# A change to a kernel

A Trainium2 kernel in raw Bass. Each change is traced through the code before it is run; then its result is given, and at the end why.

## The inputs

From the reference program:

~~~python
D_MODEL = 1024
BATCH = 1
SEQ = 512
DEPTH = 1
DEC_BATCH = 8
DEC_SEQ = 8
PAST_LEN = 2048
PAGE_SIZE = 128
HEAD_DIM = 64
MIX_WIDTH = D_MODEL
A_WIDTH = MIX_WIDTH // 2
B_WIDTH = MIX_WIDTH - A_WIDTH
A_HEADS = A_WIDTH // HEAD_DIM
B_HEADS = B_WIDTH // (2 * HEAD_DIM)
B_VDIM = 2 * HEAD_DIM
DILATIONS = ((128, 1), (512, 4), (2048, 16))
WINDOW_MAX = 2048
BAND_BLOCK = 128
D_FF = ((8 * D_MODEL // 3 + 127) // 128) * 128
ROPE_THETA = 10000.0
LN_EPS = 1e-5
RMS_EPS = 1e-5
DEEPNORM_ALPHA = (2.0 * DEPTH) ** 0.25
DEEPNORM_BETA = (8.0 * DEPTH) ** -0.25
FFN_RES = 0.5
N_ADA = 9
QKV_SPLITS = (A_WIDTH, 2 * A_WIDTH, 3 * A_WIDTH,
              3 * A_WIDTH + 2 * B_HEADS * HEAD_DIM,
              3 * A_WIDTH + 4 * B_HEADS * HEAD_DIM)
QKV_WIDTH = 3 * A_WIDTH + 4 * B_HEADS * HEAD_DIM + B_HEADS * B_VDIM
kernel_name = "hybrid_dilated_diff_attn_decoder_step"
_drawn_inputs = setup_inputs
def setup_inputs(seed: int = 0) -> dict:
    key = jax.random.key(seed)
    ks = jax.random.split(key, 24)
    f32 = jnp.float32
    n_pages = PAST_LEN // PAGE_SIZE
    n_pool = (DEC_BATCH * n_pages * 5) // 4
    w_buf = min(WINDOW_MAX, PAST_LEN)
    def nrm(k, shape, scale=1.0):
        return jax.random.normal(k, shape, f32) * scale
    perm = jax.random.permutation(ks[8], n_pool)
    page_table = perm[: DEC_BATCH * n_pages].reshape(DEC_BATCH, n_pages).astype(jnp.int32)
    return {
        "x_prompt": nrm(ks[0], (BATCH, SEQ, D_MODEL)),
        "x_sample": nrm(ks[1], (DEC_BATCH, DEC_SEQ, D_MODEL)),
        "c_prompt": nrm(ks[2], (BATCH, D_MODEL)),
        "c_sample": nrm(ks[3], (DEC_BATCH, D_MODEL)),
        "cache_win_k": nrm(ks[4], (DEPTH, DEC_BATCH, w_buf, A_HEADS, HEAD_DIM)),
        "cache_win_v": nrm(ks[5], (DEPTH, DEC_BATCH, w_buf, A_HEADS, HEAD_DIM)),
        "cache_diff_k": nrm(ks[6], (DEPTH, n_pool, PAGE_SIZE, B_HEADS, 2, HEAD_DIM)),
        "cache_diff_v": nrm(ks[7], (DEPTH, n_pool, PAGE_SIZE, B_HEADS, B_VDIM)),
        "page_table": page_table,
        "ln_g": 1.0 + nrm(ks[9], (DEPTH, 3, D_MODEL), 0.02),
        "ln_b": nrm(ks[10], (DEPTH, 3, D_MODEL), 0.02),
        "w_ada": nrm(ks[11], (DEPTH, D_MODEL, N_ADA * D_MODEL), D_MODEL ** -0.5),
        "b_ada": nrm(ks[12], (DEPTH, N_ADA * D_MODEL), 0.02),
        "ffn1_w_in": nrm(ks[13], (DEPTH, D_MODEL, 2 * D_FF), D_MODEL ** -0.5),
        "ffn1_w_out": nrm(ks[14], (DEPTH, D_FF, D_MODEL), DEEPNORM_BETA * D_FF ** -0.5),
        "ffn2_w_in": nrm(ks[15], (DEPTH, D_MODEL, 2 * D_FF), D_MODEL ** -0.5),
        "ffn2_w_out": nrm(ks[16], (DEPTH, D_FF, D_MODEL), DEEPNORM_BETA * D_FF ** -0.5),
        "w_qkv": nrm(ks[17], (DEPTH, D_MODEL, QKV_WIDTH), D_MODEL ** -0.5),
        "w_o": nrm(ks[18], (DEPTH, MIX_WIDTH, D_MODEL), DEEPNORM_BETA * MIX_WIDTH ** -0.5),
        "diff_lambda": nrm(ks[19], (DEPTH, 4, HEAD_DIM), 0.1),
        "subln_g": 1.0 + nrm(ks[20], (DEPTH, B_VDIM), 0.02),
    }
def setup_inputs(seed=0):
    import zlib
    import numpy as np
    out = dict(_drawn_inputs(seed))
    spreads = {}
    factors = {'diff_lambda': 3.619, 'subln_g': 29.619, 'cache_win_k': 3.828, 'cache_win_v': 3.541}
    for name, (base, spread) in spreads.items():
        noise = np.random.default_rng([zlib.crc32(name.encode()), seed]).standard_normal(out[name].shape)
        drawn = base * np.exp(spread * noise) if base else spread * noise
        out[name] = __import__('jax').numpy.asarray(drawn.astype(out[name].dtype))
    for name, factor in factors.items():
        out[name] = (out[name] * factor).astype(out[name].dtype)
    return out
~~~

## The kernel

This version passes the check below. Parts that the changes do not touch are left out, as marked.

~~~python
import math
from contextlib import ExitStack
import concourse.bass as bass
import numpy as np
from concourse import mybir
F32 = mybir.dt.float32
F32R = mybir.dt.float32r
I32 = mybir.dt.int32
ALU = mybir.AluOpType
ACT = mybir.ActivationFunctionType
AX_X = mybir.AxisListType.X
ds = bass.ds
P = 128
D = 1024
DB = D // P
NPR = 512
PT_ = NPR // P
NB = 8
NS = 8
NSM = NB * NS
T = NPR + NSM
# ... lines 22 to 47 left out
A_CHUNKS = (4, 4, 2, 2)
B_CHUNKS = (4, 4, 4, 4)
# ... lines 50 to 81 left out
def build(nc, x_prompt, x_sample, c_prompt, c_sample, win_k, win_v, diff_k, diff_v, page_table, ln_g, ln_b,
# ... lines 83 to 85 left out
    with ExitStack() as ctx:
        sems = {}
        def sem(name):
            if name not in sems:
                sems[name] = ctx.enter_context(nc.semaphore(name))
            return sems[name]
# ... lines 92 to 101 left out
        one_v, _ = place("one_v", [P, P])
        modT, _ = place("modT", [P, NM, DB, NC_])
        colT, _ = place("colT", [P, 128])
        stat, _ = place("stat", [P, 64])
# ... lines 106 to 117 left out
        tmp, _ = place("tmp", [P, 4, T])
        hreg = at[0]
        hhi, _ = place("hhi", [P, DB, T], F32R)
        hlo, hend = place("hlo", [P, DB, T], F32R)
# ... lines 122 to 177 left out
        def kv(slot):
            return kv01[:, slot] if slot < 2 else kv23[:, slot - 2]
        ps = ctx.enter_context(nc.psum_tensor("ps", [P, 8, 512], F32))
        block = ctx.enter_context(nc.Block())
        def pairs(eng, n, body, tail=0, head=1):
# ... lines 183 to 189 left out
        class Weights:
            def __init__(self, name, chunks, width, before, run=0):
                self.chunks, self.width, self.before, self.base = chunks, width, before, run * chunks
                self.landed = [sem(f"{name}_landed{slot}") for slot in range(2)]
                self.hi, self.lo, self.used = sem(name + "_hi"), sem(name + "_lo"), sem(name + "_used")
# ... lines 195 to 197 left out
        wo = Weights("w_o", DB, DB * P, qkv)
        in3 = Weights("w_in", 2 * FB, DB * P, wo, run=1)
        out3 = Weights("w_out", 2 * DB, HB * P, in3, run=1)
        def load_chunk(ph, c, slot, src, nk):
            if not (isinstance(c, int) and c < 2):
                nc.sync.wait_ge(ph.lo, ph.base + c - 1)
            elif ph.before:
                nc.sync.wait_ge(ph.before.lo, ph.before.base + ph.before.chunks - 1 + c)
            dst = w32[:, slot, 0:ph.width].rearrange("p (k n) -> p k n", k=nk)
            nc.sync.dma_start(dst, src).then_inc(ph.landed[slot], 16)
        def split_hi(ph, c, slot):
            n = c // 2 * 16 if isinstance(c, int) else (c - slot) * 8
            nc.scalar.wait_ge(ph.landed[slot], 8 * ph.base + n + 16)
            if not (isinstance(c, int) and c < 2):
                nc.scalar.wait_ge(ph.used, ph.base + c - 1)
            elif ph.before:
                nc.scalar.wait_ge(ph.before.used, ph.before.base + ph.before.chunks - 1 + c)
            w = ph.width
            nc.scalar.activation(whi[:, slot, 0:w], w32[:, slot, 0:w], ACT.Copy).then_inc(ph.hi, 1)
        def split_lo(ph, c, slot):
            nc.vector.wait_ge(ph.hi, ph.base + c + 1)
            w = ph.width
            nc.vector.tensor_tensor(wlo[:, slot, 0:w], w32[:, slot, 0:w], whi[:, slot, 0:w].bitcast(F32),
                                    ALU.subtract).then_inc(ph.lo, 1)
        def block_products(ph, slot, k, xhi, xlo, kk, kall, banks, h):
            m = None
            wh = whi[:, slot, k * P:(k + 1) * P]
            wl = wlo[:, slot, k * P:(k + 1) * P]
            for n, (w, x) in enumerate(((wh, xhi), (wh, xlo), (wl, xhi))):
# ... lines 227 to 241 stand in the diff
                    for h in range(2):
                        m = pe.matmul(ps[:, banks + h, 0:TH], w, x[:, kk, h * TH:(h + 1) * TH],
                                      start=(kk == 0 and n == 0), stop=(kk == kall - 1 and n == 2))
            m.then_inc(ph.used, 1)
        def fuse_affine(st):
# ... lines 247 to 260 left out
        def centre_samples(st):
            nc.vector.tensor_tensor(xT[:, :, NPR:T], xT[:, :, NPR:T],
                                    ps[:, 4, TQ:TQ + NSM].unsqueeze(1).to_broadcast([P, DB, NSM]),
# ... lines 264 to 270 left out
        def normalise_samples(st):
            eng = nc.vector
            eng.wait_ge(sem("step_scen"), st + 1)
            eng.tensor_tensor(xT[:, :, NPR:T], xT[:, :, NPR:T],
                              ps[:, 5, TQ:TQ + NSM].unsqueeze(1).to_broadcast([P, DB, NSM]),
                              ALU.mult).then_inc(sem("step_snrm"), 1)
        def modulate_vector(st):
# ... lines 278 to 281 left out
            for d in range(DB):
# ... lines 283 to 289 left out
                eng.scalar_tensor_tensor(out=tmp[:, d % 2, 0:NPR], in0=xT[:, d, 0:NPR], scalar=modT[:, 3 * st + 1, d, 0:1],
                                         in1=hhi[:, d, 0:NPR].bitcast(F32), op0=ALU.mult,
                                         op1=ALU.subtract).then_inc(sem("step_rest"), 1)
                if d == 3:
                    eng.wait_ge(sem("step_shi"), st + 1)
                    eng.tensor_tensor(hlo[:, :, NPR:T], tmp[:, 2, 0:DB * NSM].rearrange("p (d s) -> p d s", s=NSM),
                                      hhi[:, :, NPR:T].bitcast(F32), ALU.subtract).then_inc(sem("step_slo"), 1)
        def modulate_scalar(st):
            eng = nc.scalar
            def lower(d):
                eng.wait_ge(sem("step_rest"), st * DB + d + 1)
                eng.activation(hlo[:, d, 0:NPR], tmp[:, d % 2, 0:NPR], ACT.Identity, bias=modT[:, 3 * st, d, 0:1],
                               scale=1.0).then_inc(sem("step_hlo"), 1)
# ... lines 303 to 306 left out
            for d in range(DB):
# ... lines 308 to 311 left out
                eng.activation(hhi[:, d, 0:NPR], xT[:, d, 0:NPR], ACT.Identity, bias=modT[:, 3 * st, d, 0:1],
                               scale=modT[:, 3 * st + 1, d, 0:1]).then_inc(sem("step_hhi"), 1)
                if d >= 1:
                    lower(d - 1)
                if d == 3:
                    eng.wait_ge(sem("step_sh"), 2 * st + 2)
                    eng.activation(hhi[:, :, NPR:T], tmp[:, 2, 0:DB * NSM].rearrange("p (d s) -> p d s", s=NSM),
                                   ACT.Copy).then_inc(sem("step_shi"), 1)
            lower(DB - 1)
        def modulate_pool(st):
# ... lines 322 to 327 left out
            hs = tmp[:, 2, 0:DB * NSM].rearrange("p (d b s) -> p d b s", b=NB, s=NS)
            xs = xT[:, :, NPR:T].rearrange("p d (b s) -> p d b s", s=NS)
            wide = lambda i: modT[:, i, :, 1:NC_].unsqueeze(3).to_broadcast([P, DB, NB, NS])
            eng.tensor_tensor(hs, xs, wide(3 * st + 1), ALU.mult).then_inc(sem("step_sh"), 1)
            eng.wait_ge(sem("step_sh"), 2 * st + 1)
            eng.tensor_tensor(hs, hs, wide(3 * st), ALU.add).then_inc(sem("step_sh"), 1)
            eng.wait_ge(sem("step_sh"), 2 * st + 2)
            eng.wait_ge(sem("step_rest"), st * DB + DB)
            for d in range(DB):
                g = colA[:, (st - 1) * DB + d:(st - 1) * DB + d + 1] if st else ALPHA
                b = colA[:, 24 + (st - 1) * DB + d:25 + (st - 1) * DB + d] if st else 0.0
# ... lines 339 to 345 stand in the diff
                return slice(32 * j, 32 * j + 32), slice(j * TQ, (j + 1) * TQ)
            def shift():
                pe.wait_ge(sem("step_acc"), st * (DB - 1) + 3)
                pe.matmul(ps[:, 6, 0:NPR], one_h[:], tmp[:, 3, 0:NPR], start=True, stop=True)
                pe.matmul(ps[:, 4, 0:NSM], one_h[:], tmp[:, 3, NPR:T], start=True, stop=True).then_inc(sem("step_s"), 1)
# ... lines 351 to 360 left out
                    m = pe.matmul(ps[r, 4, 0:TQ], one_d[:, 0:32], x[:, c], start=first, stop=not first,
                                  tile_position=(0, 32 * j), skip_group_check=True)
                return m
            def mean_samples(x, first):
                return pe.matmul(ps[:, 4, TQ:TQ + NSM], one_d[:], x[:, NPR:T], start=False, stop=not first, skip_group_check=True)
# ... lines 366 to 371 stand in the diff
                    slot = hh if n_half == 2 else d % 2
                    pe.wait_ge(ph.lo, ph.base + n_half * d + hh + 1)
                    hooks = {5: shift} if n_half == 1 and d == 4 else {}
                    if n_half == 2 and d == 0:
                        done = (st // 2 + 1) * FB
                        if hh == 0:
                            pe.wait_ge(sem("ffn_silu"), done)
# ... lines 379 to 385 stand in the diff
                        for v in range(6):
                            variance(v)
                if n_half == 1 and d == 6:
                    for v in range(4):
                        variance(v)
            for v in range(6 if n_half == 2 else 4, DB - 1):
                variance(v)
            pe.wait_ge(sem("step_acc"), (st + 1) * (DB - 1))
            mean_quarters(tmp[:, 3, :], True)
            mean_samples(tmp[:, 3, :], True)
            mean_wide(tmp[:, 3, :], True)
# ... lines 397 to 402 left out
            for j in range(3):
                pe.matmul(ps[:, 7, j * TQ:(j + 1) * TQ], sel[:, j, :], tmp[:, 1, 0:TQ], start=True, stop=True)
            pe.matmul(ps[:, 7, 3 * TQ:NPR], sel[:, 3, :], tmp[:, 1, 0:NPR - 3 * TQ], start=True, stop=True)
            pe.matmul(ps[:, 5, TQ:TQ + NSM], sel[:, 3, :], tmp[:, 1, NPR - 3 * TQ:TQ], start=True,
                      stop=True).then_inc(sem("step_bc"), 1)
        CENTRED = 3
        def project_vector(st, ph, n_half, i_gate, after):
            eng = nc.vector
            n = DB * n_half
# ... lines 412 to 414 left out
            def shift_samples(d0):
                eng.tensor_tensor(xT[:, d0:d0 + 4, NPR:T], xT[:, d0:d0 + 4, NPR:T],
                                  ps[:, 4, 0:NSM].unsqueeze(1).to_broadcast([P, 4, NSM]),
                                  ALU.subtract).then_inc(sem("step_sub"), 1)
            if n_half == 2:
                split_lo(ph, 1, 1)
            for d in range(DB):
                if n_half == 2 and 2 * d + 2 < n:
                    split_lo(ph, 2 * d + 2, 0)
                if d == DB - 1 and after:
                    split_lo(after, 0, 0)
# ... lines 426 to 430 left out
                eng.wait_ge(ph.used, ph.base + n_half * (d + 1))
# ... lines 432 to 442 left out
                gs = tmp[:, 2, 0:NSM].rearrange("p (b s) -> p b s", s=NS)
                eng.tensor_tensor(gs, ps[:, b + 1, NPR - TH:TH].rearrange("p (b s) -> p b s", s=NS),
                                  modT[:, i_gate, d, 1:NC_].unsqueeze(2).to_broadcast([P, NB, NS]),
                                  ALU.mult).then_inc(sem("step_gs"), 1)
                eng.wait_ge(sem("step_gs"), st * DB + d + 1)
                eng.tensor_tensor(xT[:, d, NPR:T], xT[:, d, NPR:T], tmp[:, 2, 0:NSM],
                                  ALU.add).then_inc(sem("step_res"), 1)
                if n_half == 2 and 2 * d + 3 < n:
                    split_lo(ph, 2 * d + 3, 1)
                if n_half == 1 and d + 2 < n:
                    split_lo(ph, d + 2, d % 2)
                accs = st * (DB - 1)
                if d == 4:
                    eng.wait_ge(sem("step_acc"), accs + 3)
                    eng.scalar_tensor_tensor(out=tmp[:, 3, 0:NPR], in0=ps[:, 6, 0:NPR], scalar=-4.0, in1=tmp[:, 3, 0:NPR],
                                             op0=ALU.mult, op1=ALU.add)
                    eng.scalar_tensor_tensor(out=tmp[:, 3, NPR:T], in0=ps[:, 4, 0:NSM], scalar=-4.0, in1=tmp[:, 3, NPR:T],
# ... lines 460 to 473 left out
            eng.tensor_tensor(tmp[:, 0, TQ:2 * TQ], ps[:, 5, 0:TQ], tmp[:, 0, 0:TQ], ALU.subtract).then_inc(sem("step_vv"), 1)
            centre(st, 0)
            eng.wait_ge(sem("step_std"), st + 1)
            eng.reciprocal(tmp[:, 1, 0:TQ], tmp[:, 0, 2 * TQ:3 * TQ]).then_inc(sem("step_rs"), 1)
# ... lines 478 to 485 left out
        def project_scalar(st, ph, n_half, i_ln, after):
# ... lines 487 to 509 left out
            eng.activation(tmp[:, 0, 0:TQ], ps[:, 4, 0:TQ], ACT.Square).then_inc(sem("step_msq"), 1)
            eng.wait_ge(sem("step_vv"), st + 1)
            eng.activation(tmp[:, 0, 2 * TQ:3 * TQ], tmp[:, 0, TQ:2 * TQ], ACT.Sqrt, bias=stat[:, 5:6],
                           scale=1.0).then_inc(sem("step_std"), 1)
            for d in range(DB if st == 2 else 0):
# ... lines 515 to 518 left out
                eng.activation(xT[:, d, :], xT[:, d, :], ACT.Identity, bias=b, scale=g).then_inc(sem("step_x"), 1)
        LATE = 4
        def ffn_in_tensor(st, ffn, ph):
            pe = nc.tensor
            def first_pair():
# ... lines 524 to 526 left out
                for k in range(DB + LATE):
                    for gu in range(2):
                        if k == 0:
                            pe.wait_ge(ph.lo, ph.base + gu + 1)
# ... lines 531 to 533 left out
                    for gu in range(2):
                        if k >= LATE:
# ... lines 536 to 538 left out
                            if k == DB + LATE - 1:
                                m.then_inc(ph.used, 1)
            def body(j, par):
# ... lines 542 to 545 left out
                for gu in range(2):
# ... lines 547 to 549 left out
                    pe.wait_ge(ph.lo, ph.base + 2 * j + gu + 1)
# ... lines 551 to 554 left out
        def ffn_in_scalar(st, ffn, ph, after):
            eng = nc.scalar
            def body(j, par):
# ... lines 558 to 562 left out
                eng.wait_ge(ph.used, ph.base + 2 * j + 1)
# ... lines 564 to 575 left out
        def ffn_in_vector(st, ffn, ph, after):
            eng = nc.vector
            def body(j, par):
# ... lines 579 to 583 left out
                eng.wait_ge(ph.used, ph.base + 2 * j + 2)
# ... lines 585 to 675 left out
        def start_pool():
# ... lines 677 to 679 left out
            eng.memset(one_v[:], 1.0 / P).then_inc(sem("pool_set"), 1)
            eng.memset(stat[:, 5:6], LN_EPS).then_inc(sem("pool_set"), 1)
# ... lines 682 to 714 left out
        def start_scalar():
# ... lines 716 to 723 left out
            eng.activation(stat[:, 0:2], stat[:, 0:2], ACT.Exp).then_inc(sem("lam_exp"), 1)
# ... lines 725 to 729 left out
        def start_vector():
# ... lines 731 to 735 left out
            eng.reduce_sum(stat[:, 0:2], lamp[:], AX_X).then_inc(sem("lam_dots"), 1)
# ... lines 737 to 740 left out
            eng.tensor_copy(xT[:, :, NPR:T], ps[:, 3, :].rearrange("p (k s) -> p k s", s=NSM)).then_inc(sem("xs_copied"), 1)
            eng.wait_ge(sem("lam_exp"), 1)
            eng.tensor_tensor(stat[:, 2:3], stat[:, 1:2], stat[:, 0:1], ALU.subtract).then_inc(sem("lam_sub"), 1)
            eng.wait_ge(sem("lam_sub"), 1)
            eng.tensor_scalar(stat[:, 3:4], stat[:, 2:3], -LAM_INIT, None, ALU.add).then_inc(sem("lam"), 1)
            eng.tensor_scalar(stat[:, 4:5], colT[:, 120:121], 1.0 - LAM_INIT, None, ALU.mult).then_inc(sem("lam"), 1)
# ... lines 747 to 750 left out
        ROTS = (0, 1, 3, 4)
        VS = (2, 5)
# ... lines 753 to 756 left out
        def qkv_sync(load):
# ... lines 758 to 765 left out
            def store(g):
                op, os_ = (flat(a) for a in outs[g])
                ready = "rot" if g in ROTS else "vout"
                base = (ROTS if g in ROTS else VS).index(g) * (PT_ + 1)
                for t in range(PT_ + 1):
                    eng.wait_ge(sem(ready), (base + t + 1) * (2 if g in ROTS else 1))
# ... lines 772 to 775 left out
            for g in range(6):
                for c in range(4):
                    load_chunk(qkv, 4 * g + c, c % 2, w[:, 2 * c:2 * c + 2, g * QW:(g + 1) * QW], 2)
                if g == 0:
                    eng.wait_ge(out1.used, 2 * DB)
# ... lines 781 to 790 left out
            eng.wait_ge(qkv.used, 24)
# ... lines 792 to 801 left out
        def tile_summed(eng, g, t):
            if t < PT_:
                eng.wait_ge(sem("qkv_sum"), PT_ * g + t + 1)
            else:
                eng.wait_ge(qkv.used, 4 * g + 4)
        TURNS = ((), (0, 1), (2, 3), (4,))
        def qkv_tensor():
            pe = nc.tensor
            for g in range(7):
                for c in range(4):
                    if g < 6:
                        slot = c % 2
                        pe.wait_ge(qkv.lo, 4 * g + c + 1)
                        if g == 0:
                            pe.wait_ge(sem("step_hlo"), DB + 2 * c + 2)
                        for t in range(PT_ + 1):
# ... lines 818 to 826 left out
                            for k in range(2):
                                kk = 2 * c + k
# ... lines 829 to 835 left out
                        m.then_inc(qkv.used, 1)
# ... lines 837 to 839 left out
        def qkv_scalar():
            eng = nc.scalar
            def copy_turned(g, t):
# ... lines 843 to 847 left out
                eng.activation(dst, src, ACT.Copy, scale=(SCALE if g in (0, 3) else 1.0)).then_inc(sem("qk_copied"), 1)
# ... lines 849 to 852 left out
            for g in range(6):
                for c in range(4):
                    if 4 * g + c >= 2:
                        split_hi(qkv, 4 * g + c, c % 2)
# ... lines 857 to 867 left out
        def qkv_vector():
# ... lines 869 to 891 left out
            for g in range(6):
                for c in range(4):
                    if 4 * g + c >= 2:
                        split_lo(qkv, 4 * g + c, c % 2)
# ... lines 896 to 900 left out
        QUARTERS = 8
# ... lines 902 to 904 left out
        CH = (A_CHUNKS, B_CHUNKS)
        WID = (A_KEYS, PAST)
        DMAS = ((2, 2, 1, 1), (4, 4, 4, 4))
# ... lines 908 to 910 left out
            return tile * P if m else min(tile, A_FAR) * FARW + max(tile - A_FAR, 0) * P
        def tile0(m, c):
            return sum(CH[m][:c])
        def chunk_keys(m, c):
            return CH[m][c] * keys_of(m, tile0(m, c))
# ... lines 916 to 921 stand in the diff
            return (b, i - lag) if i >= lag else (b - 1, i - lag + QUARTERS)
        def alive(b):
            return not isinstance(b, int) or 0 <= b < NB
        def mixer_of(b, run):
            return run if not isinstance(b, int) else int(b >= 4)
        def over_sequences(eng, body):
# ... lines 928 to 931 left out
            with eng.Fori(5, NB) as b:
                body(b, 1)
            body(NB, 1)
        def each_sequence(body):
            for b in range(NB + 1):
                body(b, int(b >= 4))
        def quarters(b):
            return range(QUARTERS if alive(b) else DRAIN)
        def step_of(pm, i):
            return divmod(i, 4) if pm == 0 else (i % 2, i // 2)
        def turn_of(pm, b, i):
            return QUARTERS * b + i if pm == 0 else 16 + 4 * b + i // 2
# ... lines 944 to 953 left out
        def norm_head(b, i, run, at_quarter):
            return run == 1 and not (isinstance(b, int) and b == 4) and i == at_quarter
# ... lines 956 to 958 left out
        def attend_loads():
# ... lines 960 to 962 left out
            pool = [diff_k.rearrange("l n p h c e -> (l n) p (h c e)"), diff_v.rearrange("l n p h v -> (l n) p (h v)")]
            def load(b, i, is_v):
                m, c = divmod(i, 4)
                n, tile = CH[m][c], tile0(m, c)
                if m == 1:
# ... lines 968 to 979 stand in the diff
                        src = far[is_v][ds(b, 1), :, tile + k:tile + k + 2, :].rearrange("a g j c -> (a g) j c")
                        eng.dma_start(slot[0:FARW, k:k + 2, :], src).then_inc(s, 16)
                elif m == 0:
                    t0 = tile - A_FAR
                    src = near[is_v][ds(b, 1), :, t0:t0 + n, :].rearrange("a p t c -> (a p) t c")
                    eng.dma_start(slot[:, 0:n, :], src).then_inc(s, 16)
                else:
                    for k in range(n):
                        src = pool[is_v][ds(page[k], 1), :, :].rearrange("a p c -> (a p) c")
                        eng.dma_start(slot[:, k, :], src).then_inc(s, 16)
            return load
        def attend_sync(load):
            eng = nc.sync
            def body(b, run):
                for i in quarters(b):
                    if alive(b) and (b, i) not in ((0, 0), (0, 1)):
                        load(b, i, 0)
                    if isinstance(b, int) and b == 0 and i == 1:
# ... lines 998 to 1005 left out
        def attend_pool():
            eng = nc.gpsimd
            eng.memset(QB[:], 0.0).then_inc(sem("d_zero"), 1)
            eng.wait_ge(qkv.used, 24)
# ... lines 1010 to 1014 left out
            def body(b, run):
                pm = mixer_of(b, run)
                for i in quarters(b):
                    if not alive(b):
                        continue
                    m, c = divmod(i, 4)
                    n = QUARTERS * b + i
                    if c == 0:
                        if positive(n - 4):
# ... lines 1024 to 1031 left out
                    if positive(n - 1):
# ... lines 1033 to 1035 left out
                    if pm == 1 and i == 6 or pm == 0 and i in (2, 6):
                        hd = head_of(pm, b, i)
                        if positive(hd - (pm == 0)):
# ... lines 1039 to 1046 left out
        def attend_tensor():
# ... lines 1048 to 1050 left out
            def turn_keys(b, i, f):
                m, c = divmod(i, 4)
                nt, kw = CH[m][c], keys_of(m, tile0(m, c))
                q = QUARTERS * b + i
                if f == 0:
                    pe.wait_ge(sem(f"k_landed{c % 2}"), landed_at(b, m, c))
                if positive(2 * q + f // 2):
                    pe.wait_ge(sem("d_kcv" if f % 2 else "d_kca"), 2 * q + f // 2)
                for k in range(nt):
                    mm = pe.transpose(ps[:, f % 2, k * kw:(k + 1) * kw], kv(c % 2)[0:kw, k, f * P:(f + 1) * P], ident[0:kw, 0:kw])
                mm.then_inc(sem("d_kt"), 1)
            def scores(b, i):
                m, c = divmod(i, 4)
                w, q = chunk_keys(m, c), QUARTERS * b + i
                pe.wait_ge(sem("d_kca"), 2 * q + 2)
                pe.wait_ge(sem("d_kcv"), 2 * q + 2)
                if positive(q):
# ... lines 1068 to 1072 left out
            def scores_new(b, i):
                m = i // 4
                pe.wait_ge(sem("d_qb"), 4 * b + 2 * m + 2)
                pe.wait_ge(sem("p_max"), QUARTERS * b + i + 1)
                for f in range(4):
                    mm = pe.matmul(ps[32 * f:32 * f + 32, 5, 0:NSM], QB[:, m, f, :], KT[:, 4 * m + f, NPR:T], start=True, stop=True,
                                   tile_position=(0, 32 * f))
                mm.then_inc(sem("d_snew"), 1)
            def turn_weights(b, i, new):
# ... lines 1082 to 1085 left out
                if not new and positive(5 * u + c):
                    pe.wait_ge(sem("d_ptc"), 5 * u + c + (c > 0))
                if new:
                    mm = pe.transpose(ps[0:NSM, 2, 0:P], S[m][:, WID[m]:WID[m] + NSM], ident[:])
                else:
                    t0, kw = tile0(m, c), keys_of(m, tile0(m, c))
                    for k in range(CH[m][c]):
                        o = key0(m, t0 + k)
                        mm = pe.transpose(ps[0:kw, 3, k * P:(k + 1) * P], S[m][:, o:o + kw], ident[:])
                mm.then_inc(sem("d_pt"), 1)
            def values(b, i):
                m, c = divmod(i, 4)
                u = 2 * b + m
                pe.wait_ge(sem(f"v_landed{c % 2}"), landed_at(b, m, c))
                pe.wait_ge(sem("d_ptc"), 5 * u + c + 2)
                if c == 0 and positive(2 * u):
                    pe.wait_ge(sem("d_out"), 2 * u)
                for k in range(CH[m][c]):
                    tile = tile0(m, c) + k
# ... lines 1105 to 1111 stand in the diff
                            pe.matmul(ps[32 * f:32 * f + 32, 4, 0:P], PTd[0:NSM, NPAGE, 32 * f:32 * f + 32],
                                      V[0:NSM, m, PT_, f * P:(f + 1) * P], start=False, stop=False,
                                      tile_position=(0, 32 * f), skip_group_check=True)
                mm.then_inc(sem("d_pv"), 1)
            def prompt_score(b, i, pm):
                h, q = step_of(pm, i)
                n, w = QUARTERS * b + i, (q + 1) * P
                pe.wait_ge(sem("p_query"), n + 1)
                if positive(n):
# ... lines 1121 to 1125 left out
            def prompt_turn(b, i, pm):
# ... lines 1127 to 1129 left out
                if positive(r):
# ... lines 1131 to 1135 left out
            def prompt_values(b, i, pm):
# ... lines 1137 to 1139 left out
                if pm == 1 and positive(b - 4):
                    pe.wait_ge(sem("r_std"), b - 4)
                if positive(hd):
# ... lines 1143 to 1149 left out
            def body(b, run):
                for i in quarters(b):
# ... lines 1152 to 1160 left out
                    if alive(lb):
                        if li % 4 == 0 and alive(b):
                            pe.wait_ge(sem("d_smax"), QUARTERS * b + i)
# ... lines 1164 to 1181 left out
                    if norm_head(b, i, run, 3):
                        pe.wait_ge(sem("r_sq"), b - 4)
                        pe.matmul(ps[:, 7, :], one_v[:], rms, start=True, stop=True).then_inc(sem("r_mean"), 1)
            over_sequences(pe, body)
        def attend_scalar():
            eng = nc.scalar
            col = lambda k, i: stat[:, k + i % 4:k + i % 4 + 1]
            def evacuate(b, i, f):
                m, c = divmod(i, 4)
                w, q = chunk_keys(m, c), QUARTERS * b + i
                eng.wait_ge(sem("d_kt"), 4 * q + f + 1)
# ... lines 1193 to 1208 left out
            def copy_weights(b, i, new):
# ... lines 1210 to 1215 left out
                if new:
                    eng.activation(PTd[0:NSM, NPAGE, :], ps[0:NSM, 2, 0:P], ACT.Copy).then_inc(sem("d_ptc"), 1)
                else:
                    t0, nt, kw = tile0(m, c), CH[m][c], keys_of(m, tile0(m, c))
                    eng.activation(PTd[0:kw, t0:t0 + nt, :], ps[0:kw, 3, 0:nt * P].rearrange("p (t r) -> p t r", r=P),
                                   ACT.Copy).then_inc(sem("d_ptc"), 1)
            def exp(b, m):
                w = WID[m] + NSM
                eng.wait_ge(sem("d_neg"), 2 * b + m + 1)
                eng.activation(S[m][:, 0:w], S[m][:, 0:w], ACT.Exp, bias=stat[:, 41:42], scale=1.0,
                               accum_out=stat[:, 42:43]).then_inc(sem("d_exp"), 1)
            def body(b, run):
                for i in quarters(b):
# ... lines 1229 to 1246 left out
                    if norm_head(b, i, run, 4):
                        eng.wait_ge(sem("r_mean"), b - 4)
                        eng.activation(rms, ps[:, 7, :], ACT.Sqrt, bias=stat[:, 5:6], scale=1.0).then_inc(sem("r_std"), 1)
# ... lines 1250 to 1252 left out
        def attend_vector():
            eng = nc.vector
            col = lambda k, i: stat[:, k + i % 4:k + i % 4 + 1]
            def evacuate(b, i, f):
                m, c = divmod(i, 4)
                w, q = chunk_keys(m, c), QUARTERS * b + i
                eng.wait_ge(sem("d_kt"), 4 * q + f + 1)
# ... lines 1260 to 1272 left out
            def prompt_norm(b, i, pm):
# ... lines 1274 to 1281 left out
                elif h == 1:
                    eng.tensor_scalar(own, own, col(20, i), stat[:, 3:4], ALU.mult, ALU.mult).then_inc(sem("p_second"), 1)
# ... lines 1284 to 1291 left out
            def top(b, i):
                m, c = divmod(i, 4)
                w, o = chunk_keys(m, c), key0(m, tile0(m, c))
                bias = past_a[:, o:o + w] if m == 0 else zeros[:, 0:w]
                eng.wait_ge(sem("d_sc"), QUARTERS * b + i + 1)
                eng.tensor_tensor_reduce(out=S[m][:, o:o + w], in0=ps[:, 2, 0:w], in1=bias, scale=1.0, scalar=MASKED,
                                         op0=ALU.add, op1=ALU.max, accum_out=stat[:, 32 + c:33 + c]).then_inc(sem("d_smax"), 1)
            def body(b, run):
                for i in quarters(b):
# ... lines 1301 to 1303 left out
                    if c == 1 and alive(b - 1):
                        eng.wait_ge(sem("d_rl"), u - 1)
                        eng.wait_ge(sem("d_pv"), 4 * (u - 2) + 4)
                        eng.tensor_scalar(On[:], ps[:, 4, 0:P], stat[:, 43 + m:44 + m], None, ALU.mult).then_inc(sem("d_on"), 1)
                    if alive(b):
                        evacuate(b, i, 1)
                    if c == 1 and alive(b - 1):
# ... lines 1311 to 1317 left out
                        else:
                            eng.tensor_scalar(part[:], turned_o[:, :, NS:2 * NS], stat[:, 3:4], None, ALU.mult).then_inc(sem("d_out"), 1)
# ... lines 1320 to 1324 left out
                    if c == 1 and alive(pb):
                        eng.wait_ge(sem("d_exp"), u)
                        eng.reciprocal(stat[:, 44 - m:45 - m], stat[:, 42:43]).then_inc(sem("d_rl"), 1)
                    if alive(b):
                        evacuate(b, i, 3)
                        if c == 0:
                            eng.wait_ge(sem("d_snew"), u + 1)
                            eng.tensor_tensor(S[m][:, o:o + NSM], ps[:, 5, 0:NSM], new_ab[:, m, ds(b, 1), :].rearrange("p a k -> p (a k)"),
                                              ALU.add).then_inc(sem("d_new"), 1)
                        prompt_norm(b, i, mixer_of(b, run))
                        if c == 1:
                            eng.wait_ge(sem("d_new"), u + 1)
                            eng.reduce_max(stat[:, 36:37], S[m][:, o:o + NSM], AX_X).then_inc(sem("d_mnew"), 1)
# ... lines 1338 to 1347 left out
                    if norm_head(b, i, run, reciprocal_quarters(b)[-1]):
                        eng.wait_ge(sem("r_rs"), 4 * b - 16)
                        head = QT[:, ds(b - 1, 1), 0:NPR].rearrange("p a t -> p (a t)")
                        eng.scalar_tensor_tensor(out=head, in0=head, scalar=stat[:, 4:5], in1=rms,
                                                 op0=ALU.mult, op1=ALU.mult).then_inc(sem("r_rms"), 1)
                    if alive(b) and c == 3:
                        eng.wait_ge(sem("d_smax"), QUARTERS * b + i + 1)
                        eng.wait_ge(sem("d_mnew"), u + 1)
                        if positive(u):
                            eng.wait_ge(sem("d_neg"), u)
                            eng.wait_ge(sem("d_rl"), u)
                        eng.reduce_max(stat[:, 40:41], stat[:, 32:37], AX_X).then_inc(sem("d_mall"), 1)
                        eng.wait_ge(sem("d_mall"), u + 1)
                        eng.tensor_scalar(stat[:, 41:42], stat[:, 40:41], -1.0, None, ALU.mult).then_inc(sem("d_neg"), 1)
# ... lines 1362 to 1386 stand in the diff
                upper(d)
        def mix_vector():
            eng = nc.vector
# ... lines 1390 to 1409 stand in the diff
                kg, t = divmod(i, PT_ + 1)
                n = tokens(t)
                if t == 0:
                    pe.wait_ge(sem("step_x"), 4 * kg + 4)
                if i >= 8:
# ... lines 1415 to 1443 left out
        def _(sp):
# ... lines 1445 to 1452 left out
            for d in range(DB):
                load_chunk(wo, d, d % 2, wo_v[:, :, d * P:(d + 1) * P], DB)
# ... lines 1455 to 1470 left out
        def _(act):
            start_scalar()
            split_hi(in1, 0, 0)
            split_hi(in1, 1, 1)
# ... lines 1475 to 1481 left out
            project_scalar(1, wo, 1, 1, in3)
# ... lines 1483 to 1487 left out
        def _(dve):
            start_vector()
            split_lo(in1, 0, 0)
            split_lo(in1, 1, 1)
# ... lines 1492 to 1499 left out
            project_vector(1, wo, 1, 5, in3)
# ... lines 1501 to 1503 left out
            end_vector()
        @block.tensor
        def _(pe):
            start_tensor()
            ffn_in_tensor(0, 0, in1)
# ... lines 1509 to 1516 stand in the diff
_INS = ["x_prompt", "x_sample", "c_prompt", "c_sample", "cache_win_k", "cache_win_v", "cache_diff_k", "cache_diff_v",
        "page_table", "ln_g", "ln_b", "w_ada", "b_ada", "ffn1_w_in", "ffn1_w_out", "ffn2_w_in", "ffn2_w_out",
        "w_qkv", "w_o", "diff_lambda", "subln_g"]
_CONSTS = ["ident", "rope", "mask_a", "mask_b", "past_a", "new_ab"]
_OUTS = [(1, 512, 1024), (8, 8, 1024), (1, 1, 512, 8, 64), (1, 1, 512, 8, 64), (1, 8, 8, 8, 64), (1, 8, 8, 8, 64),
# ... lines 1522 to 1539 left out
~~~

## The check

Each version is built for the chip and then run in the instruction-level simulator with its race detector on. The run must end, and the outputs must be finite and agree with the reference within bounds. A version can fail by a data race, a semaphore race, a deadlock, NaN or inf, wrong values, a read of memory that it has not written, or a refusal by the build. The simulator fills memory that was never written with NaN and refuses most reads of bytes that still belong to an earlier tile. The race detector takes semaphore waits and drains, with what follows from them, as order. Queue order serves between TensorE's matmuls and transposes, except in the row-tile case below; on another engine it does not order a compute instruction's write after an earlier compute instruction's read, whatever the distance. It also counts as data races, when nothing orders them, two engines on one PSUM bank and 32-partition quadrant, reads included; two matmuls from different row tiles of one tiling mode into one bank and quadrant; and two Pool instructions in which different Q7 cores both read or both write the same 16 partitions, the cores being counted from each operand's start partition. A wait on an engine's compute instruction covers its earlier compute instructions. Most reads of SBUF or PSUM bytes last written under another tensor's name are refused, padding included.

## Change 1, to the kernel above

~~~diff
--- before.py
+++ after.py
@@ -227,15 +227,13 @@
                 m = nc.tensor.matmul(ps[:, banks + h, 0:TH], w, x[:, kk, h * TH:(h + 1) * TH],
                                      start=(kk == 0 and n == 0), stop=(kk == kall - 1 and n == 2))
             return m
-        def chunk_products(ph, slot, nk, xhi, xlo, k0, kall, banks, halves=None, middle=None):
+        def chunk_products(ph, slot, nk, xhi, xlo, k0, kall, banks, middle=None):
             pe = nc.tensor
             m = None
             for k in range(nk):
                 kk = k0 + k
                 if middle and k in middle:
                     middle[k]()
-                if halves:
-                    pe.wait_ge(sem(halves[0]), halves[1] + kk + 1)
                 wh = whi[:, slot, k * P:(k + 1) * P]
                 wl = wlo[:, slot, k * P:(k + 1) * P]
                 for n, (w, x) in enumerate(((wh, xhi), (wh, xlo), (wl, xhi))):
@@ -339,7 +337,7 @@
                 eng.tensor_scalar(xT[:, d, :], xT[:, d, :], g, b, ALU.mult, ALU.add).then_inc(sem("step_xa"), 1)
         def squares(st):
             return sqf if st == 1 else sqh
-        def project_tensor(st, ph, nk_chunk, n_half, xhi, xlo, halves=None):
+        def project_tensor(st, ph, nk_chunk, n_half, xhi, xlo):
             pe = nc.tensor
             kall = nk_chunk * n_half
             def quarter(j):
@@ -366,6 +364,10 @@
             def mean_wide(x, first):
                 return pe.matmul(ps[:, 6, 0:NPR], one_d[:], x[:, 0:NPR], start=first, stop=not first)
             for d in range(DB):
+                if n_half == 1 and d < 2:
+                    if d == 0:
+                        mix_pair()
+                    continue
                 if d >= 2:
                     pe.wait_ge(sem("step_res"), st * DB + d - 1)
                 for hh in range(n_half):
@@ -379,7 +381,7 @@
                             pe.wait_ge(sem("ffn_fflo"), done - 1)
                         else:
                             hooks[nk_chunk - 1] = lambda: pe.wait_ge(sem("ffn_fflo"), done)
-                    chunk_products(ph, slot, nk_chunk, xhi, xlo, hh * nk_chunk, kall, 2 * (d % 2), halves if d == 0 else None, hooks)
+                    chunk_products(ph, slot, nk_chunk, xhi, xlo, hh * nk_chunk, kall, 2 * (d % 2), hooks)
                     if n_half == 2 and hh == 0 and d == 4:
                         shift()
                     if n_half == 2 and hh == 0 and d == 7:
@@ -916,6 +918,10 @@
         def landed_at(b, m, c):
             before = sum(DMAS[k][j] for k in range(2) for j in range(4) if j % 2 == c % 2 and (k, j) <= (m, c))
             return 16 * (b * sum(DMAS[k][j] for k in range(2) for j in range(4) if j % 2 == c % 2) + before)
+        def in_key_slot(b, i):
+            return isinstance(b, int) and b == NB - 1 and i >= QUARTERS - 2
+        def value_slot(b, i):
+            return i % 2 if in_key_slot(b, i) else 2 + i % 2
         def positive(n):
             return not isinstance(n, int) or n > 0
         def back(b, i, lag):
@@ -968,12 +974,14 @@
                     page = [eng.value_load(pages[0:1, ds(b * NPAGE + tile + k, 1)], min_val=0,
                                            max_val=diff_k.shape[1] - 1) for k in range(n)]
                 q = QUARTERS * b + i
-                if positive(q - 1):
+                if is_v and in_key_slot(b, i):
+                    eng.wait_ge(sem("d_kt"), 4 * q + 4)
+                elif positive(q - 1):
                     if is_v:
                         eng.wait_ge(sem("d_pv"), q - 1)
                     else:
                         eng.wait_ge(sem("d_kt"), 4 * q - 4)
-                slot = kv(2 * is_v + c % 2)
+                slot = kv(value_slot(b, i) if is_v else c % 2)
                 s = sem(f"{'kv'[is_v]}_landed{c % 2}")
                 if m == 0 and tile < A_FAR:
                     for k in range(0, n, 2):
@@ -1105,7 +1113,7 @@
                     kw = keys_of(m, tile)
                     for f in range(4):
                         mm = pe.matmul(ps[32 * f:32 * f + 32, 4, 0:P], PTd[0:kw, tile, 32 * f:32 * f + 32],
-                                       kv(2 + c % 2)[0:kw, k, f * P:(f + 1) * P], start=(tile == 0), stop=(tile == sum(CH[m]) - 1),
+                                       kv(value_slot(b, i))[0:kw, k, f * P:(f + 1) * P], start=(tile == 0), stop=(tile == sum(CH[m]) - 1),
                                        tile_position=(0, 32 * f), skip_group_check=True)
                     if tile == 0:
                         for f in range(4):
@@ -1362,25 +1370,36 @@
             eng.wait_ge(sem("d_zero"), 3)
             eng.wait_ge(sem("new_masks"), 16)
             each_sequence(body)
-        def mix_tensor():
+        def mix_pair():
             pe = nc.tensor
             pe.wait_ge(sem("m_sq"), 1)
-            pe.matmul(ps[:, 0, 0:4 * NSM], one_v[:], tmp[:, 0, 0:4 * NSM], start=True, stop=True).then_inc(sem("m_mean"), 1)
+            pe.matmul(ps[:, 5, 0:4 * NSM], one_v[:], tmp[:, 0, 0:4 * NSM], start=True, stop=True).then_inc(sem("m_mean"), 1)
+            for part_ in range(2):
+                for d in range(2):
+                    if part_ == 0:
+                        pe.wait_ge(wo.lo, wo.base + d + 1)
+                    for k in range(4 * part_, 4 * part_ + 4):
+                        if d == 0:
+                            pe.wait_ge(sem("m_hlo"), k + 1)
+                        for hf in range(2):
+                            m = block_products(wo, d, k, hhi, hlo, k, DB, 2 * d, hf)
+                    if part_ == 1:
+                        m.then_inc(wo.used, 1)
         def mix_scalar():
             eng = nc.scalar
             def upper(d):
                 eng.activation(hhi[:, d, :], QT[:, d, :], ACT.Copy).then_inc(sem("m_hhi"), 1)
+            split_hi(wo, 0, 0)
             eng.wait_ge(sem("d_out"), 4 * NB)
             eng.activation(tmp[:, 0, 0:4 * NSM].rearrange("p (f s) -> p f s", f=4), QT[:, 4:8, NPR:T],
                            ACT.Square).then_inc(sem("m_sq"), 1)
             upper(0)
             upper(1)
             eng.wait_ge(sem("m_mean"), 1)
-            eng.activation(tmp[:, 1, 0:4 * NSM], ps[:, 0, 0:4 * NSM], ACT.Sqrt, bias=stat[:, 5:6], scale=1.0).then_inc(sem("m_std"), 1)
+            eng.activation(tmp[:, 1, 0:4 * NSM], ps[:, 5, 0:4 * NSM], ACT.Sqrt, bias=stat[:, 5:6], scale=1.0).then_inc(sem("m_std"), 1)
+            split_hi(wo, 1, 1)
             upper(2)
             upper(3)
-            split_hi(wo, 0, 0)
-            split_hi(wo, 1, 1)
             eng.wait_ge(sem("m_rms"), 1)
             eng.wait_ge(sem("r_rms"), 4)
             for d in range(4, DB):
@@ -1390,20 +1409,20 @@
             def lower(d):
                 eng.wait_ge(sem("m_hhi"), d + 1)
                 eng.tensor_tensor(hlo[:, d, :], QT[:, d, :], hhi[:, d, :].bitcast(F32), ALU.subtract).then_inc(sem("m_hlo"), 1)
+            split_lo(wo, 0, 0)
             lower(0)
             lower(1)
+            split_lo(wo, 1, 1)
+            lower(2)
+            lower(3)
             eng.wait_ge(sem("m_std"), 1)
             eng.reciprocal(tmp[:, 1, 0:4 * NSM], tmp[:, 1, 0:4 * NSM]).then_inc(sem("m_rs"), 1)
             eng.wait_ge(sem("m_rs"), 1)
             eng.scalar_tensor_tensor(out=QT[:, 4:8, NPR:T], in0=QT[:, 4:8, NPR:T], scalar=stat[:, 4:5],
                                      in1=tmp[:, 1, 0:4 * NSM].rearrange("p (f s) -> p f s", f=4),
                                      op0=ALU.mult, op1=ALU.mult).then_inc(sem("m_rms"), 1)
-            split_lo(wo, 0, 0)
-            lower(2)
-            lower(3)
             for d in range(4, DB):
                 lower(d)
-            split_lo(wo, 1, 1)
         def end_tensor():
             pe = nc.tensor
             for i in range(2 * (PT_ + 1)):
@@ -1509,8 +1528,7 @@
             project_tensor(0, out1, HB, 2, ffhi, fflo)
             qkv_tensor()
             attend_tensor()
-            mix_tensor()
-            project_tensor(1, wo, DB, 1, hhi, hlo, ("m_hlo", 0))
+            project_tensor(1, wo, DB, 1, hhi, hlo)
             ffn_in_tensor(2, 1, in3)
             project_tensor(2, out3, HB, 2, ffhi, fflo)
             end_tensor()
~~~

### Trace

1. Hunks in order.
 - `chunk_products` loses `halves` and its wait `pe.wait_ge(sem(halves[0]), halves[1] + kk + 1)`, the wait on `m_hlo`.
 - `project_tensor` loses the argument. For `n_half == 1` it runs `mix_pair()` at d=0 and skips d=0 and d=1.
 - `in_key_slot` and `value_slot` are new. For an integer b=7 and i=6,7 the values use kv slots 0,1 in place of 2,3.
 - In `load`, such a value load waits on `d_kt >= 4*q+4` instead of `d_pv >= q-1`. Its destination is `kv(value_slot(b, i))`, but its semaphore stays `v_landed{c % 2}`.
 - `values` reads `kv(value_slot(b, i))`.
 - `mix_pair`: the mean moves from bank 0 to bank 5, and blocks 0 and 1 of `wo` are interleaved in two parts over banks 0-3.
 - `mix_scalar` and `mix_vector` reorder the `wo` splits among the `upper`/`lower` calls.
 - The call site drops `mix_tensor()`.

2. Are the removed `m_hlo` waits replaced? In `mix_pair`, part 0, d=0, k=0..3 waits `m_hlo >= 1..4`. Block d=1 comes after on the same queue and reads the same k. Part 1, d=0, k=4..7 waits 5..8. `lower(d)` itself waits `m_hhi >= d+1`, so hhi is covered as well. Closed by `pe.wait_ge(sem("m_hlo"), k + 1)`.

3. Accumulation flags. `block_products` starts with kk==0 and n==0 and stops at kk==7 and n==2. Block 0 opens banks 0,1 and block 1 opens banks 2,3 (`2 * d`). Each bank holds one group, so a start clears only its own bank, and leaving block 0 open while block 1 runs does no harm. `m` is the last matmul of each block in part 1, giving `wo.used` 1 and then 2. `project_vector` waits 1 for d=0 and 2 for d=1.

4. Bank 5: earlier it held the `scores_new` result, read by the vector add that increments `d_new`. `m_sq` follows `d_out >= 4*NB`, whose values depend on the exponentials and so on those adds. The Sqrt reads bank 5 after `m_mean`. While it reads, PE fills banks 0-3, so there is no bank conflict. Old bank 0-3 contents were evacuated before the weights and values behind `d_out` could finish.

5. Can the reordered mix deadlock? Scalar: `split_hi(wo,0,0)` waits for landing and `qkv.used >= 23`; then come d_out, m_sq, upper 0,1, m_mean, split_hi 1, upper 2,3, m_rms. Vector: `split_lo` 0 needs hi 1; lower 0,1; split_lo 1 needs hi 2, which needs m_mean, which needs m_sq only; lower 2,3; m_std; m_rms. PE gives m_mean before any `wo.lo` wait. No cycle appears. Chunk 2 still waits `wo.used >= 1`. Whether whi or wlo slot 0 shares bytes with an attention buffer depends on placement lines that are left out.

6. Value slots: bytes first. Key chunk (7,6) has c=2, slot 0, q=62. Its value load waits `d_kt >= 252`. Each quarter adds four to `d_kt`, so 4*63=252 means all transposes of quarter 62 have read slot 0. (7,7) waits 256 for slot 1. No later key load exists, so the bytes of slots 0 and 1 are safe. Loader and reader must both see b as an integer. That holds if both reach (7,6) through `back(8, ...)` in the drain. The lags are in left-out lines.

7. Semaphores next: the destination buffer moved but the counter did not. For m=1, `DMAS` is 4 per chunk. `v_landed0` takes per sequence 2+1+4+4=11 DMAs, so 176. `landed_at(7,1,0)` = 16*(77+2+1+4) = 1344 for quarter 60. `landed_at(7,1,2)` = 1408 for quarter 62.
 What holds load 62 back until PE has passed its wait for 1344? Before the change it was `d_pv >= 61`: `d_pv` counts one per quarter, so values(60) had finished, and with it its wait `v_landed0 >= 1344`. That wait is now gone for 62.

8. Does `d_kt >= 252` supply the same order? `turn_keys` of quarter 62 comes well ahead of values(60). The vector code at c == 1 of unit u waits only `d_pv >= 4*(u-2)+4`, so values trail keys by several quarters, needing as they do the softmax of the whole unit. So `d_kt` 252 says nothing about values(60).
 Does the preceding value load supply it? Load 61 is not in the key slots and waits `d_pv >= 60`, meaning values(59) has finished. PE may not yet have reached values(60), and load 60, released at `d_pv >= 59`, may still be in flight.

9. Run it. `v_landed0` stands at 1280 after quarter 58. Load 60 issues four DMAs worth 64, then load 61 passes at `d_pv` 60. Load 62 follows at once with four more DMAs on `v_landed0`. PE waits for 1344 with eight DMAs able to contribute. 1344 can come from 40 increments of load 60 plus 24 of load 62, with part of a page of slot 2 still stale. The Trainium skill's DMA page says exactly this of two DMAs in flight on one semaphore, and adds that completion on an issuing queue is not FIFO. A shared issuing queue therefore does not restore the order.

10. The same for the odd parity: load 63 waits `d_kt >= 256`. It follows load 62, which brings no `d_pv` wait, so only `d_pv >= 60` holds, while its old wait was 62. Loads 61 and 63 can both feed `v_landed1` before PE's wait for quarter 61. Between the four DMAs within one chunk this does not arise, since PE waits only for their full sum.

11. Weighing: the mix reorder and bank moves close on the printed waits. The value-slot change keeps byte order in the key slots but lets increments of quarters 62 and 63 meet the waits of quarters 60 and 61. That stands on every schedule as a missing order, and it comes before the mix. A stale read of slot 2 would be its consequence. The forecast is a semaphore race. What could overturn it is an extra wait in the left-out loader lines, or a detector that takes DMAs of one queue in order.

Verdict before the run: it fails with a semaphore race (chance of passing: 27 in 100).

### Result

The version failed with a semaphore race.

~~~text
SemaphoreRace: PE (I-14475) waits for semaphore $143 v_landed0 >= 1344, which can be met by SP (I-3978) (incremented it to 1296), SP (I-3983) (incremented it to 1312), SP (I-3988) (incremented it to 1328), SP (I-3993) (incremented it to 1344) and also by SP (I-4092) (incremented it to 1360), SP (I-4097) (incremented it to 1376), SP (I-4102) (incremented it to 1392), SP (I-4107) (incremented it to 1408): on hardware the wait may pass after either.
~~~

## Trying a fix

Step 9 of the trace found this: on `v_landed0`, PE's wait for 1344 belongs to quarter 60, and the message's increments 1360 to 1408 are load 62's. A repair must separate those counts without restoring the later `d_pv` wait. Step 10's odd pair, quarters 61 and 63, needs it too.

~~~diff
--- before.py
+++ after.py
@@ -983,5 +983,5 @@
                         eng.wait_ge(sem("d_kt"), 4 * q - 4)
                 slot = kv(value_slot(b, i) if is_v else c % 2)
-                s = sem(f"{'kv'[is_v]}_landed{c % 2}")
+                s = sem(f"v_key_landed{c % 2}" if is_v and in_key_slot(b, i) else f"{'kv'[is_v]}_landed{c % 2}")
                 if m == 0 and tile < A_FAR:
                     for k in range(0, n, 2):
@@ -1105,5 +1105,8 @@
                 m, c = divmod(i, 4)
                 u = 2 * b + m
-                pe.wait_ge(sem(f"v_landed{c % 2}"), landed_at(b, m, c))
+                if in_key_slot(b, i):
+                    pe.wait_ge(sem(f"v_key_landed{c % 2}"), 16 * DMAS[m][c])
+                else:
+                    pe.wait_ge(sem(f"v_landed{c % 2}"), landed_at(b, m, c))
                 pe.wait_ge(sem("d_ptc"), 5 * u + c + 2)
                 if c == 0 and positive(2 * u):
~~~

Each new semaphore counts one chunk, four DMAs and 64, so loads 62 and 63 can no longer meet the waits for 1344 or its odd counterpart. The `d_kt` waits still guard the bytes of slots 0 and 1. Two more semaphores are needed. A left-out wait on the old final totals, or a fault in the early `wo` splits or the new bank use that this race hid, could still fail the run, but neither is indicated by the printed lines. Chance of passing: 80 in 100.

The patched version failed with a data race.

~~~text
RaceCondition: Single-core race (core 0)
WRITE(wlo_63) without proper synchronization with prior op READ(VH1_108) which is DVE instruction #1057, but this WRITE is only synchronized with DVE instructions through #1056.
Prior Instruction I-8373 : DVE TensorScalarPtr wait:S[r_rs]>=16 out=[dt.float32@QT_83_set+4032:[[4608, 128], [1, 512]]] in=[dt.float32@QT_83_set+4032:[[4608, 128], [1, 512]], dt.float32@stat_54_set+4:[[64, 128], [1, 1]], dt.float32@VH1_108_set:[[512, 128], [1, 512]]] op0=AluOpType.mult reverse0=False op1=AluOpType.mult reverse1=False apply_transpose=False is_tensor_scalar_addr=False is_scalar_tensor_tensor=True is_tensor_tensor_scan=False negate_second_output=False  update:S[r_rms]++1
[cut]
~~~

### A second try, on top of the first

The semaphore race of the first try is gone, and a fault that it hid now shows. The message, cut after its first instruction, sets a write of `wlo` against the read of `VH1` by I-8373, DVE #1057. That instruction waits `r_rs` for 16, which is `4 * b - 16` at b=8, so it is the fourth `r_rms`. Change 1 moved `split_lo(wo, 0, 0)` to the head of `mix_vector`, where its `wo.hi` wait covers only #1056. The old place came after the wait on `m_rs`, a DVE increment covering all earlier ones. The repair here is to supply completion of attention's reads before both `wlo` splits. Waiting for `r_rms` 4 covers #1057; the wait for `d_out` 32 goes beside it. At the head, both also cover slot 1 and the earlier `lower` calls.

~~~diff
--- before.py
+++ after.py
@@ -1413,4 +1413,6 @@
                 eng.wait_ge(sem("m_hhi"), d + 1)
                 eng.tensor_tensor(hlo[:, d, :], QT[:, d, :], hhi[:, d, :].bitcast(F32), ALU.subtract).then_inc(sem("m_hlo"), 1)
+            eng.wait_ge(sem("r_rms"), 4)
+            eng.wait_ge(sem("d_out"), 4 * NB)
             split_lo(wo, 0, 0)
             lower(0)
~~~

The wait for `r_rms` 4 orders the named read before `wlo` is written, and `d_out` 32 covers earlier attention results. Neither depends on a `wo` split: `mix_scalar` already waits for both counts, and the fourth `r_rms` precedes `mix_vector` on DVE, so no deadlock should arise. The early `split_hi(wo, 0, 0)` is also ahead of its old waits; a reader of bytes shared with `whi`, or the new bank order, remains the main risk. Chance of passing: 77 in 100.

The patched version passed the check.

The run confirms that both reported races are gone, though not on a chip. The new semaphores cure the first. The second patch may wait for more than needed: the message asks only for order after the read that increments `r_rms`, and the patch also waits for `d_out` 32. It holds `split_lo(wo, 0, 0)` behind both waits.

"its `wo.hi` wait covers only #1056" has no support: the message does not say which wait gives the order through #1056, and `split_hi(wo, 0, 0)` precedes the scalar's wait on `d_out`. The message names no slot, so naming slot 0 was a guess. Slot 1's `wo.hi` follows `d_out`, and its split lacked `r_rms` too. If only slot 1 shares bytes with `VH1`, an `r_rms` wait before `split_lo(wo, 1, 1)` is the narrower place; if slot 0 does, the wait belongs at the head.

## Why change 1 failed

A DMA's increments that a wait does not count must be ordered after that wait, or after the increments that it counts. The message and the Trainium skill's DMA page show what happens otherwise when both are in flight on one semaphore. Before the change, load 62 waited for `d_pv >= 61`, so `values` of quarter 60 had passed its own wait. A chip could be harmed: each DMA adds 16 single increments from engines that finish independently, so part of slot 2 may be stale when PE reads it.

The second rule is the check's: on DVE, queue order does not order a write after an earlier read. The read is the last head's use of `rms`. The writer is one of the two `wlo` splits that the change moved forward. Slot 0's has only `wo.hi` 1, which the scalar gives before its wait on `d_out`. Slot 1's has `wo.hi` 2, which comes from the scalar after `d_out` and `m_mean`, neither of which needs that last `r_rms`. Before the change, DVE's wait on `m_rs` stood before both splits, and its waits on `m_hhi` for blocks 4 to 7 before slot 1's as well.

The trace in hindsight. Steps 7 to 9 decided the first fault. Step 11 is false where "the mix reorder and bank moves close on the printed waits". `split_lo(wo, 1, 1)` used to follow `lower(4)` onward, whose `m_hhi` comes after the scalar's `r_rms >= 4`. `split_lo(wo, 0, 0)` used to follow DVE's wait on `m_rs`. The moves lost that order, and no printed wait before either split replaced it. The second run shows that `wlo` shares bytes with `VH1`, which is `rms`. The message does not name the slot, and the placement is left out.

Step 5 had left an overlap with an attention buffer open for weight slot 0 only, and missed slot 1. Step 4 on banks 0-3 and step 6 on lags rested on left-out lines. Step 10's second race, on `v_landed1`, is gone from the patched version through `v_key_landed1`. The first message settles step 11's two doubts: no hidden wait or queue order separates the loads.

To carry over. When a DMA gets a new destination buffer and its slot-free wait is swapped, check whether the old wait also kept its increments behind the consumer's wait on the shared landing semaphore. When a write is moved ahead of other work, list the waits that this work had supplied to it.
